# A change to a kernel

A Trainium2 kernel in Tile. Each change is traced through the code before it is run; then its result is given, and at the end why.

## The inputs

From the reference program:

~~~python
D_MODEL = 1024
BATCH = 1
SEQ = 1024
DEPTH = 1
CHUNK = 64
D_SSM = D_MODEL // 2
SSM_GROUP = 16
N_GROUPS = D_SSM // SSM_GROUP
STATE = 64
N_HEADS = 8
HEAD_DIM = 64
D_ATTN = N_HEADS * HEAD_DIM
D_IN = D_SSM + 3 * D_ATTN
D_FF = 4 * D_MODEL
Q_BLOCK = 128
EPS = 1e-6
DT_MIN = 1e-3
DT_MAX = 1e-1
kernel_name = "hybrid_s5_stickbreaking_gated_block"
_drawn_inputs = setup_inputs
def setup_inputs(seed: int = 0) -> dict:
    key = jax.random.key(seed)
    ks = jax.random.split(key, 22)
    f32 = jnp.float32
    def nrm(k, shape, scale):
        return jax.random.normal(k, shape, f32) * scale
    x = nrm(ks[0], (BATCH, SEQ, D_MODEL), 1.0)
    norm_mix = 1.0 + nrm(ks[1], (DEPTH, D_MODEL), 0.02)
    w_in = nrm(ks[2], (DEPTH, D_MODEL, D_IN), D_MODEL ** -0.5)
    A_re = -0.5 + nrm(ks[3], (DEPTH, N_GROUPS, STATE), 0.01)
    A_im = jnp.pi * jnp.arange(STATE, dtype=f32) + nrm(ks[4], (DEPTH, N_GROUPS, STATE), 0.01)
    log_dt = jax.random.uniform(ks[5], (DEPTH, N_GROUPS), f32, math.log(DT_MIN), math.log(DT_MAX))
    B_re = nrm(ks[6], (DEPTH, N_GROUPS, STATE, SSM_GROUP), (2 * SSM_GROUP) ** -0.5)
    B_im = nrm(ks[7], (DEPTH, N_GROUPS, STATE, SSM_GROUP), (2 * SSM_GROUP) ** -0.5)
    C_re = nrm(ks[8], (DEPTH, N_GROUPS, SSM_GROUP, STATE), STATE ** -0.5)
    C_im = nrm(ks[9], (DEPTH, N_GROUPS, SSM_GROUP, STATE), STATE ** -0.5)
    D_skip = nrm(ks[10], (DEPTH, D_SSM), 1.0)
    w_glu = nrm(ks[11], (DEPTH, D_SSM, D_SSM), D_SSM ** -0.5)
    b_glu = nrm(ks[12], (DEPTH, D_SSM), 0.02)
    w_up_ssm = nrm(ks[13], (DEPTH, D_SSM, D_MODEL), D_SSM ** -0.5)
    w_up_attn = nrm(ks[14], (DEPTH, D_ATTN, D_MODEL), D_ATTN ** -0.5)
    w_gate = nrm(ks[15], (DEPTH, D_MODEL, 2 * D_MODEL), D_MODEL ** -0.5)
    b_gate = nrm(ks[16], (DEPTH, 2 * D_MODEL), 0.02)
    w_out = nrm(ks[17], (DEPTH, D_MODEL, D_MODEL), D_MODEL ** -0.5)
    norm_mlp = 1.0 + nrm(ks[18], (DEPTH, D_MODEL), 0.02)
    w_ff1 = nrm(ks[19], (DEPTH, D_MODEL, D_FF), D_MODEL ** -0.5)
    w_ff2 = nrm(ks[20], (DEPTH, D_FF, D_MODEL), D_FF ** -0.5)
    norm_final = 1.0 + nrm(ks[21], (D_MODEL,), 0.02)
    return {"x": x, "norm_mix": norm_mix, "w_in": w_in, "A_re": A_re, "A_im": A_im,
            "log_dt": log_dt, "B_re": B_re, "B_im": B_im, "C_re": C_re, "C_im": C_im,
            "D_skip": D_skip, "w_glu": w_glu, "b_glu": b_glu, "w_up_ssm": w_up_ssm,
            "w_up_attn": w_up_attn, "w_gate": w_gate, "b_gate": b_gate, "w_out": w_out,
            "norm_mlp": norm_mlp, "w_ff1": w_ff1, "w_ff2": w_ff2, "norm_final": norm_final}
def setup_inputs(seed=0):
    import zlib
    import numpy as np
    out = dict(_drawn_inputs(seed))
    spreads = {}
    factors = {'norm_mix': 5.266,
     'A_re': 200.0,
     'A_im': 79.128,
     'log_dt': 81.368,
     'B_re': 157.36,
     'B_im': 155.744,
     'C_re': 155.568,
     'C_im': 160.472,
     'b_glu': 29.336,
     'b_gate': 8.0,
     'norm_mlp': 3.335,
     'norm_final': 21.186}
    for name, (base, spread) in spreads.items():
        noise = np.random.default_rng([zlib.crc32(name.encode()), seed]).standard_normal(out[name].shape)
        drawn = base * np.exp(spread * noise) if base else spread * noise
        out[name] = __import__('jax').numpy.asarray(drawn.astype(out[name].dtype))
    for name, factor in factors.items():
        out[name] = (out[name] * factor).astype(out[name].dtype)
    return out
~~~

## The kernel

This version passes the check below. Parts that the changes do not touch are left out, as marked.

~~~python
import math
from contextlib import ExitStack
import concourse.bass as bass
import concourse.tile as tile
from concourse import mybir
from concourse._compat import with_exitstack
F32 = mybir.dt.float32
F32R = mybir.dt.float32r
BF16 = mybir.dt.bfloat16
I32 = mybir.dt.int32
AF = mybir.ActivationFunctionType
ALU = mybir.AluOpType
PSUM = bass.MemoryType.PSUM
P = 128
T = 1024
D = 1024
KB = D // P
TB = T // P
NH = 8
GP = 16
L = 8
EPS = 1e-6
MASKED = -1.0e30
MAGIC = 12582912.0
GATES = list(range(16))
PLAIN = 1
BEFORE_Y = 18
SUMS_EACH = 3
BESIDE_Y = 4
LOADS = [(2, 3), (6, 0)]
ONACT = ()
TLO = (0, 1, 2, 3)
TTAG = ("raw", "q", "raw", "q")
ADDG = (1,)
SUMG = (3, 5, 6, 7)
SQA = (0, 2, 3, 4, 6)
LOV = (3,)
BETWEEN = ["", "", "", "", "0", "1", "2", "3"]
WOV = ()
WOR = ["raw", "raw", "raw", "q", "raw", "q", "raw", "q"]
WOA = (0, 1)
WOAT = (5, 6)
MGG = ()
LAGS = (6, 7)
SLOTS = {"raw": 2, "w": 6, "q": 3, "h": 8, "a": 24, "e": 6, "t": 2}
BANKS = {"mm": 2, "z": 3, "tr": 2, "av": 1}
@with_exitstack
def layer_kernel(ctx: ExitStack, tc: tile.TileContext, a, out):
    nc = tc.nc
    V, G, S, PE = nc.vector, nc.gpsimd, nc.scalar, nc.tensor
    cp = ctx.enter_context(tc.tile_pool(name="const", bufs=1))
    sb = ctx.enter_context(tc.tile_pool(name="slots", bufs=1))
    pp = ctx.enter_context(tc.tile_pool(name="psum", bufs=1, space=PSUM))
    dp = ctx.enter_context(tc.tile_pool(name="dram", bufs=1, space=bass.MemoryType.DRAM))
    count = [0]
    def stored(x, queue):
        count[0] += 1
        d = dp.tile([P, 1024], F32, tag=f"dram{count[0]}", name=f"dram{count[0]}")
        queue.dma_start(d, x)
        return d
    def load(src, tag):
        x = slot(tag)
        nc.sync.dma_start(x, src)
        return x
    def slot(tag, dtype=F32, cols=1024):
        count[0] += 1
        return sb.tile([P, cols], dtype, tag=tag, bufs=SLOTS[tag], name=f"{tag}{count[0]}")
    def bank(tag, dtype=F32):
        count[0] += 1
        return pp.tile([P, 512], dtype, tag=tag, bufs=BANKS[tag], name=f"{tag}{count[0]}")
    def f32(x):
        return x.bitcast(F32)
    iext = cp.tile([P, 15, 16], F32, name="iext")
    G.memset(iext, 0.0)
    G.affine_select(out=iext[:, 0:8, :].rearrange("p a b -> p (a b)"),
                    in_=iext[:, 0:8, :].rearrange("p a b -> p (a b)"),
                    compare_op=ALU.not_equal, fill=1.0, base=0, pattern=[[-1, P]], channel_multiplier=1)
    iflat = iext.rearrange("p a b -> p (a b)")
    ident = iflat[:, 0:P]
    identb = cp.tile([P, P], BF16, name="identb")
    V.tensor_copy(identb, ident)
    maskb = cp.tile([P, P], BF16, name="maskb")
    G.memset(maskb, 0.0)
    G.affine_select(out=maskb, in_=maskb, compare_op=ALU.is_gt, fill=MASKED, base=0, pattern=[[-1, P]],
                    channel_multiplier=1)
    vec = cp.tile([P, 36], F32, name="vec")
    ones = cp.tile([P, 1], F32, name="ones")
    V.memset(ones, 1.0)
    S.activation(ones, ones, AF.Sqrt)
    def load_w(src, tag="w"):
        return split_w(load(src, "raw"), tag)
    def split_w(raw, tag="w"):
        hi, lo = slot(tag, F32R), slot(tag, F32R)
        S.activation(hi, raw, AF.Copy)
        G.tensor_tensor(lo, raw, f32(hi), op=ALU.subtract)
        return hi, lo
    def ts(o, x, s1, op0, s2=None, op1=None, eng=None):
        if op1 is None:
            (eng or V).tensor_scalar(o, x, s1, None, op0=op0)
        else:
            (eng or V).tensor_scalar(o, x, s1, s2, op0=op0, op1=op1)
    def tt(o, x, y, op, eng=None):
        (eng or V).tensor_tensor(o, x, y, op=op)
    def stt(o, x, s, y, op0, op1):
        V.scalar_tensor_tensor(o, x, s, y, op0=op0, op1=op1)
    def mm3(ps, lh, rh, first, last, step=None):
        PE.matmul(ps, lhsT=lh[0], rhs=rh[0], start=first, stop=False)
        if step:
            step()
        PE.matmul(ps, lhsT=lh[0], rhs=rh[1], start=False, stop=False)
        if step:
            step()
        PE.matmul(ps, lhsT=lh[1], rhs=rh[0], start=False, stop=last)
    def at(x, *idx):
        return tuple(y[idx] for y in x)
    def project_T(wt, act, nkb, half, tag, off=0):
        ps = bank(tag)
        ht = slice(half * 512, half * 512 + 512)
        for kb in range(nkb):
            ws = slice(off + kb * P, off + kb * P + P)
            mm3(ps, at(wt, slice(None), ws), at(act[kb], slice(None), ht), kb == 0, kb == nkb - 1)
        return ps
    stat = cp.tile([P, 8, 8], F32, name="stat")
    def rstd_of(tb, n):
        ss, m, s, y, t = (stat[:, i, tb:tb + n] for i in range(5))
        V.tensor_scalar(m, ss, 1.0 / D, EPS, op0=ALU.mult, op1=ALU.add)
        S.activation(s, m, AF.Sqrt)
        V.reciprocal(y, s)
        V.tensor_tensor(t, y, y, op=ALU.mult)
        V.tensor_tensor(t, t, m, op=ALU.mult)
        V.tensor_scalar(t, t, -0.5, 1.5, op0=ALU.mult, op1=ALU.add)
        V.tensor_tensor(y, y, t, op=ALU.mult)
        return y
    def square_sum(nat, tb, junk, on_act):
        ss = stat[:, 0, tb:tb + 1]
        if on_act:
            S.activation(junk, nat, AF.Square, accum_out=ss)
        else:
            V.scalar_tensor_tensor(junk, nat, 1.0, nat, op0=ALU.mult, op1=ALU.mult, accum_out=ss)
    def normed(nat, tb, tag):
        ys = [slot(tag) for _ in nat]
        for i, (x, y) in enumerate(zip(nat, ys)):
            square_sum(x, tb + i, y, i == 0 or tb % 4 == 0)
        r = rstd_of(tb, len(nat))
        for i, (x, y) in enumerate(zip(nat, ys)):
            V.tensor_scalar(y, x, r[:, i:i + 1], None, op0=ALU.mult)
        return ys
    def transposed(ys, tb, write, pairs=((0, 1), (2, 3), (4, 5), (6, 7))):
        n = len(ys)
        for kbs in pairs:
            ps = bank("tr")
            for j in range(2):
                for i in range(n):
                    PE.transpose(ps[:, (n * j + i) * P:(n * j + i + 1) * P], ys[i][:, kbs[j] * P:(kbs[j] + 1) * P],
                                 ident)
            write(kbs, tb, [ps[:, j * n * P:(j + 1) * n * P] for j in range(2)])
    def gain(gcol, kb):
        return vec[:, gcol + kb:gcol + kb + 1]
    def split_into(dst, gcol):
        def write(kbs, tb, parts):
            for kb, pj in zip(kbs, parts):
                hi, lo = dst(kb, tb)
                S.activation(hi, pj, AF.Copy, scale=gain(gcol, kb))
                V.scalar_tensor_tensor(lo, pj, gain(gcol, kb), f32(hi), op0=ALU.mult, op1=ALU.subtract)
        return write
# ... lines 166 to 169 left out
    def load_in(n):
        for tb in range(len(xs), len(xs) + n):
            xs.append(load(a["x"][tb * P:(tb + 1) * P, :], "e" if tb < 6 else "t"))
    for n, m in LOADS:
        load_in(n)
        for j in range(len(raw_w), len(raw_w) + m):
            raw_w.append(load(a["wqkv"][4 * j], "raw" if j < 2 else "q"))
    nc.sync.dma_start(sm[:, 0:48], a["ssm_v"])
    last_norm = [None]
    def norm_in(tb):
        for i in range(2):
            square_sum(xs[tb + i], tb + i, slot("w"), tb + i in SQA)
        r = rstd_of(tb, 2)
        for i in range(2):
            last_norm[0] = V.tensor_scalar(xs[tb + i], xs[tb + i], r[:, i:i + 1], None, op0=ALU.mult)
    def turn_in(kb, tb, n):
        ps = bank(("tr", "tr", "z", "z", "av")[kb % 5])[:, 0:n * P]
        for i in range(n):
            PE.transpose(ps[:, i * P:(i + 1) * P], xs[tb + i][:, kb * P:(kb + 1) * P], ident)
        hi, lo = at(uT[kb], slice(None), slice(tb * P, (tb + n) * P))
        S.activation(hi, ps, AF.Copy, scale=gain(0, kb))
        V.scalar_tensor_tensor(lo, ps, gain(0, kb), f32(hi), op0=ALU.mult, op1=ALU.subtract)
    norm_in(0)
    w_of = [(slot("a", F32R), slot("a", F32R)) for _ in range(3)]
    for (hi, lo), x in zip(w_of, raw_w):
        S.activation(hi, x, AF.Copy)
    for o in range(0, 1024, 256):
        for (hi, lo), x in zip(w_of, raw_w):
            tt(lo[:, o:o + 256], x[:, o:o + 256], f32(hi[:, o:o + 256]), ALU.subtract, G)
    raw_w = w_of
    raws = [slot("q") for _ in range(3)]
    def raw_out(r, ps, half):
        S.activation(r[:, half * 512:half * 512 + 512], ps, AF.Copy)
    ps = [bank("mm"), bank("mm"), bank("z")]
    for tb in (0, 2):
# ... lines 205 to 207 left out
        for kb in range(KB):
            for p, wt in zip(ps, raw_w):
                ws = slice(kb * P, kb * P + P)
                mm3(p[:, tk], at(wt, slice(None), ws), at(uT[kb], slice(None), tk), kb == 0, kb == KB - 1)
        if tb == 0:
            norm_in(2)
    for r, p in zip(raws, ps):
        raw_out(r, p, 0)
    norm_in(4)
# ... lines 217 to 220 left out
    raw_of = {}
    for j, (r, wt) in enumerate(zip(raws, raw_w)):
        raw_out(r, project_T(wt, uT, KB, 1, "mm"), 1)
        raw_of[j, 0] = stored(r, nc.sync)
    nc.sync.dma_start(pk, a["ssm_bc"])
    gates = {}
    for m in GATES[0:PLAIN]:
        wt, g = load_w(a["wgate"][m], "a"), slot("raw")
        for half in range(2):
            ps = project_T(wt, uT, KB, half, "mm")
# ... lines 231 to 235 left out
    def small(n=1):
        i = nsm[0]
        nsm[0] += n
        x = sm[:, i * 16:(i + n) * 16]
        return x if n == 1 else x.rearrange("p (n c) -> p n c", n=n)
    with tc.issue_after(last_norm[0].ins):
        pv = small(3)
        lre, lim, ldt = pv[:, 0], pv[:, 1], pv[:, 2]
        def rounded(x, scale):
            n = small()
            ts(n, x, scale, ALU.mult)
            ts(n, n, MAGIC, ALU.add)
            ts(n, n, MAGIC, ALU.subtract)
            return n
        def horner(z, coef):
            q = small()
            ts(q, z, coef[-1], ALU.mult)
            for c in coef[-2::-1]:
                stt(q, q, c, z, ALU.add, ALU.mult)
            return q
        def exp_parts(x):
            xc = small()
            ts(xc, x, -88.0, ALU.max, 89.0, ALU.min)
            n = rounded(xc, 1.4426950408889634)
            r = small()
# ... lines 261 to 275 left out
        dt, _ = exp_parts(ldt)
# ... lines 277 to 293 left out
        cm1, st = small(), small()
# ... lines 295 to 303 left out
        def set_im(l, writer):
            writer(apm[:, l, 1])
            ts(apm[:, l, 0], apm[:, l, 1], -1.0, ALU.mult)
        set_im(0, lambda o: tt(o, er, st, ALU.mult))
        wi = apm[:, 0, 1]
        for l in range(1, 10):
# ... lines 310 to 312 left out
            tt(pr[l], t1, t2, ALU.subtract)
            set_im(l, lambda o: stt(o, ar, 2.0, ai, ALU.mult, ALU.mult))
        den, cfr, cfi = small(), small(), small()
        tt(t1, lre, lre, ALU.mult)
# ... lines 317 to 340 left out
    def bc(x, q, n):
        return x[:, q * 4:q * 4 + 4].unsqueeze(2).unsqueeze(3).to_broadcast([P, 4, n, 16])
    def tmps(n, second):
        w = 4 * n * 16
        o = 512 if second else 0
        return [tmp[:, o + i * w:o + (i + 1) * w].rearrange("p (g n c) -> p g n c", g=4, n=n) for i in range(2)]
    def cmul(dr, di, sr, si, ar, ai, n, conj):
        ta, tb = tmps(n, conj)
        tt(ta, sr, ar, ALU.mult)
        tt(tb, si, ai, ALU.mult)
        tt(dr, ta, tb, ALU.add if conj else ALU.subtract)
        tt(ta, si, ar, ALU.mult)
        tt(tb, sr, ai, ALU.mult)
        tt(di, ta, tb, ALU.subtract if conj else ALU.add)
    aqs = []
    for q in range(4):
# ... lines 357 to 361 left out
        for l in range(3):
            n = 1 << l
            src, dst = slice(8 - n, 8), slice(8 - 2 * n, 8 - n)
            cmul(av[:, 0, :, dst], av[:, 1, :, dst], av[:, 0, :, src], av[:, 1, :, src],
                 bc(pr[l], q, n), bc(apm[:, l, 1], q, n), n, False)
        aqs.append(aq.rearrange("p (r g x) -> p r g x", r=2, g=4))
    for q in range(4):
        gq = slice(q * 4, q * 4 + 4)
        cq = slot("raw")
        cv = cq.rearrange("p (g r s c) -> p g r s c", r=2, g=4, s=L)
        cmul(cv[:, :, 0, 0:1], cv[:, :, 1, 0:1], c_re[:, gq].unsqueeze(2), c_im[:, gq].unsqueeze(2),
             bc(pr[0], q, 1), bc(apm[:, 0, 0], q, 1), 1, True)
        ts(cv[:, :, 1, 0:1], cv[:, :, 1, 0:1], -1.0, ALU.mult)
        for l in range(3):
            n = 1 << l
            src, dst = slice(0, n), slice(n, 2 * n)
            cmul(cv[:, :, 0, dst], cv[:, :, 1, dst], cv[:, :, 0, src], cv[:, :, 1, src],
                 bc(pr[l], q, n), bc(apm[:, l, 1], q, n), n, True)
        cst.append(stored(cq, nc.sync))
    def state_weights(q):
        bq = slot("e")
        for gh in range(2):
            ps = bank("tr")
            for i in range(2):
                for r in range(2):
                    j = i * 2 + r
                    PE.transpose(ps[:, j * P:(j + 1) * P], aqs[q][:, r, gh * 2 + i], ident)
            S.activation(bq[:, gh * 512:(gh + 1) * 512], ps, AF.Copy)
        bst.append(bq.rearrange("p (g r x) -> p g r x", g=4, r=2))
    cb2 = cbd.rearrange("p (g r x) -> p g r x", g=GP, r=2)
    kc = dsk
    def lag(i):
        g, r = i // 2, i % 2
        PE.matmul(lag_ps[:, g * 32:g * 32 + 32], lhsT=aqs[g // 4][:, r, g % 4], rhs=cb2[:, g, r],
                  start=r == 0, stop=r == 1)
# ... lines 397 to 399 left out
    for s in range(L):
        ps = bank("mm")
        for kb in range(KB):
            step = (lambda: lag(next(lags))) if s in LAGS else None
            mm3(ps, at(uT[kb], slice(None), slice(s, T, L)),
                at(wss[kb // 2], slice(None), slice((kb % 2) * 512, (kb % 2) * 512 + 512)), kb == 0, kb == KB - 1, step)
        for j in range(4):
            o = uq[j].rearrange("p (g s c) -> p s g c", g=8, s=L)[:, s]
# ... lines 408 to 413 left out
    for q in range(4):
        x = slot("t")
        for gh in range(2):
# ... lines 417 to 419 left out
            S.activation(x[:, gh * 512:(gh + 1) * 512], ps, AF.Copy)
        xq.append(stored(x, nc.sync))
        s = slot("e")
        sv = s.rearrange("p (r g k) -> p r g k", r=2, g=4)
        V.memset(sv[:, :, :, 0:1], 0.0)
        for r in range(2):
# ... lines 426 to 430 left out
            S.activation(sv[:, r, :, 1:P], ps.rearrange("p (g k) -> p g k", g=4)[:, :, 0:P - 1], AF.Copy)
        sq.append(s)
    lh, rh = slice(0, 512), slice(512, 1024)
    u_of = {n: [at(uT[k + 4 * (n > 1)], slice(None), rh if n == 3 else lh) for k in range(4)] for n in (1, 2, 3)}
    u_of.update({n: [None] * 4 for n in (4, 5, 6, 7)})
    def differences(k):
# ... lines 437 to 443 left out
        for n, x, tag in ((6, g[:, rh], "hwwa"), (7, f[:, rh], "hwwa"), (4, g[:, lh], "hwwq"), (5, f[:, lh], "")):
            if n == 5:
                hi, lo = at(uT[k], slice(None), rh)
            else:
                x2 = slot(tag[k], F32R)
# ... lines 449 to 452 left out
    def pipelined(items, ahead):
        for i in range(len(items) + ahead):
            if i < len(items):
                items[i][0]()
            if i >= ahead:
                items[i - ahead][1]()
                yield
    def projected(blocks):
        st = {}
        src = [a["wgate"][p] if j == "g" else a["wqkv"][4 * j + p] for j, p in blocks]
        def keep(i):
            (j, p), r = blocks[i], st["r"][i]
            if j == "g":
                S.activation(r, r, AF.Sigmoid, bias=vec[:, 16 + p:17 + p])
                gates[p] = stored(r, nc.sync)
            else:
                raw_of[j, p] = stored(r, nc.sync)
        def operands(n):
            if n == 1:
                st["a"] = [load(x, "raw") for x in src]
            a11, a12, a21, a22 = (x[:, o] for x in st["a"] for o in (lh, rh))
            if n == 5:
                st["s"] = slot("a")
                tt(st["s"][:, lh], a21, a22, ALU.add, G if 5 in SUMG else V)
                tt(st["s"][:, rh], st["s"][:, lh], a11, ALU.subtract, G if 6 in SUMG else V)
            if "s" in st:
                s, t = st["s"][:, lh], st["s"][:, rh]
                if n == 7:
                    tt(s, a11, a21, ALU.subtract, G if 7 in SUMG else V)
                elif n == 3:
                    tt(t, a12, t, ALU.subtract, G if 3 in SUMG else V)
            x = a11 if n == 1 else a12 if n == 2 else a22 if n == 4 else s if n in (5, 7) else t
            w = slot("a", F32R)
            S.activation(w[:, lh], x, AF.Copy)
            tt(w[:, rh], x, f32(w[:, lh]), ALU.subtract, V if n in LOV else G)
            st[n] = w
        def product(n):
            ps, w = bank("mm"), st[n]
            for kb in range(4):
                ks = slice(kb * P, kb * P + P)
                mm3(ps, (w[:, lh][:, ks], w[:, rh][:, ks]), u_of[n][kb], kb == 0, kb == 3)
            if n == 1:
                st["r"] = [slot("a"), slot("a")]
            (c11, c12), (c21, c22) = ((r[:, lh], r[:, rh]) for r in st["r"])
            if n == 1:
                S.activation(c21, ps, AF.Copy)
            elif n == 2:
                tt(c11, ps, c21, ALU.add)
            elif n == 5:
                S.activation(c22, ps, AF.Copy)
            elif n == 6:
                tt(c12, ps, c21, ALU.add)
            elif n == 7:
                tt(c21, ps, c12, ALU.add)
                tt(c12, c12, c22, ALU.add, G if 0 in ADDG else V)
                tt(c22, c22, c21, ALU.add, G if 1 in ADDG else V)
            elif n == 3:
                tt(c12, ps, c12, ALU.add)
                keep(0)
            elif n == 4:
                tt(c21, ps, c21, ALU.add)
                keep(1)
        return [(lambda n=n: operands(n), lambda n=n: product(n)) for n in (1, 2, 5, 6, 7, 3, 4)]
    for k in (3, 0, 1, 2):
        differences(k)
    def prefix_sums():
        for l, first in [(l, (2 << l) - 1) for l in range(7)] + [(l, (3 << l) - 1) for l in range(5, -1, -1)]:
            n = (P - 1 - first) // (2 << l) + 1
            gap = 2 << l
            for q in range(4):
                sv = sq[q].rearrange("p (r g k) -> p r g k", r=2, g=4)
                dst = sv[:, :, :, first:first + (n - 1) * gap + 1:gap]
                src0 = first - (1 << l)
                src = sv[:, :, :, src0:src0 + (n - 1) * gap + 1:gap]
                ta, tb = (tree[q % 2][:, i * 8 * n:(i + 1) * 8 * n].rearrange("p (r g k) -> p r g k", r=2, g=4)
# ... lines 528 to 535 left out
    def ssm_y(q):
        c, x, tq = load(cst[q], "h"), load(xq[q], "h"), slot("h")
        tv = tq.rearrange("p (g t c) -> p t g c", g=8, t=L)
        for tb in range(2):
# ... lines 540 to 563 left out
        S.activation(w, w, AF.Sigmoid, scale=2.0 * math.sqrt(2.0 / math.pi) * 0.044715)
# ... lines 565 to 567 left out
        for th in range(2):
# ... lines 569 to 571 left out
            S.activation(rv[:, th * 4:th * 4 + 4], ps.rearrange("p (t k) -> p t k", t=4), AF.Copy)
        yT.append(stored(r, nc.sync))
    rest = [(j, p) for p in range(1, 4) for j in range(3)] + [("g", m) for m in GATES[PLAIN:]]
    fill = pipelined([x for i in range(0, len(rest), 2) for x in projected(rest[i:i + 2])], 2)
    left = len(rest) // 2 * 7 - BEFORE_Y - 4 * BESIDE_Y
    tree = [slot("t"), slot("t")]
    sums = prefix_sums()
    for n in range(BEFORE_Y):
        next(fill)
        for _ in range(SUMS_EACH):
            next(sums, None)
    for _ in sums:
        pass
    for q in range(4):
        ssm_y(q)
        for _ in range(BESIDE_Y):
            next(fill)
    def split(x, tag):
        hi, lo = slot(tag, F32R), slot(tag, F32R)
        S.activation(hi, x, AF.Copy)
        V.tensor_tensor(lo, x, f32(hi), op=ALU.subtract)
        return hi, lo
    ya, heads, coming_in = [], {}, {}
    half_of = [slice(0, 64), slice(64, 128)]
    def head_in(p):
        coming_in[p] = [load(raw_of[j, p], tag) for j, tag in enumerate("hhq")]
    def converted(p):
        q, k, v = coming_in[p]
        vt = slot("h")
        for th in range(2):
            ps = bank("tr")
            for i in range(4):
                j = th * 4 + i
                PE.transpose(ps[:, i * P:(i + 1) * P], v[:, j * P:(j + 1) * P], ident)
            S.activation(vt[:, th * 512:(th + 1) * 512], ps, AF.Copy)
        heads[p] = q, k, vt
    def weights(p, i, ws):
        q, k, _ = heads[p]
# ... lines 610 to 614 left out
        for e in range(2):
            if nch == 1:
                x = slot("e")
                bf.append((x[:, 0:512], x[:, 512:1024]))
            else:
                bf.append((slot("e"), slot("e")))
        for j in range(nch):
            ks = slice(j * cw, (j + 1) * cw)
            last = j == nch - 1
            ps = [bank("z") for _ in range(2)]
            for e, rows in enumerate(half_of):
                PE.matmul(ps[e][:, 0:cw], lhsT=q[rows, it], rhs=k[rows, ks], start=True, stop=not last)
            if last:
# ... lines 628 to 634 left out
        for b, f in bf:
            fr = f[:, 0:wid][:, ::-1]
            V.tensor_tensor_scan(fr, fr, fr, 1.0, op0=ALU.mult, op1=ALU.bypass)
            tt(b[:, 0:wid - 1], b[:, 0:wid - 1], f[:, 1:wid], ALU.mult, V)
            ws.append(b)
        yield
    sums_of, turns = [None], [0, None]
    def attended(p, i, ws):
        vt = heads[p][2]
        wts = {}
        def turned(jp):
            blocks = [(j, e) for j in range(2 * jp, min(2 * jp + 2, i + 1)) for e in range(2)]
            ps = bank("tr")
            for n, (j, e) in enumerate(blocks):
                PE.transpose(ps[:, n * P:(n + 1) * P], ws[e][:, j * P:(j + 1) * P], ident)
            w = len(blocks) * P
            if turns[0] % 2 == 0:
                turns[1] = slot("t")
            wt = turns[1][:, turns[0] % 2 * 512:turns[0] % 2 * 512 + 512]
            turns[0] += 1
            S.activation(wt[:, 0:w], ps[:, 0:w], AF.Copy)
            wts[jp] = wt
        def product(jp):
            if jp == 0 and i % 4 == 0:
                sums_of[0] = bank("av")
            o, wt = sums_of[0][:, i % 4 * P:(i % 4 + 1) * P], wts[jp]
            for n, j in enumerate(range(2 * jp, min(2 * jp + 2, i + 1))):
                for e, rows in enumerate(half_of):
                    PE.matmul(o[rows], lhsT=vt[:, j * P + e * 64:j * P + e * 64 + 64],
                              rhs=wt[:, (2 * n + e) * P:(2 * n + e + 1) * P], start=j == 0, stop=j == i)
            if jp == i // 2 and i % 4 == 3:
                if i == 3:
                    ya.append(slot("q"))
                S.activation(ya[p][:, i // 4 * 512:i // 4 * 512 + 512], sums_of[0], AF.Copy)
                if p < 3 and i == 7:
                    ya[p] = stored(ya[p], nc.sync)
        return [(lambda jp=jp: turned(jp), lambda jp=jp: product(jp)) for jp in range(i // 2 + 1)]
    units = [(p, i) for p in range(4) for i in range(TB)]
    head_in(0)
    converted(0)
    ws = []
    for _ in weights(0, 0, ws):
        pass
    late = None
    for k, (p, i) in enumerate(units):
        if i == 4 and p < 3:
            head_in(p + 1)
        if i == 7 and p < 3:
            converted(p + 1)
        ws_next = []
        coming = weights(*units[k + 1], ws_next) if k + 1 < len(units) else iter(())
        next(coming, None)
        steps = attended(p, i, ws)
        here = left * (k + 1) // len(units) - left * k // len(units)
        for n, (turned, product) in enumerate(steps):
            turned()
            for _ in range(here * (n + 1) // len(steps) - here * n // len(steps)):
                next(fill, None)
            if late:
                late()
            late = product
            next(coming, None)
        for _ in coming:
# ... lines 698 to 700 left out
    for _ in fill:
        pass
    def gated(fb, y, wup, m, tag):
        if fb % 2 == 0:
            ups[0] = load_w(a[wup][fb // 2])
        g, o = load(gates[m], "q"), slot(tag)
        for half in range(2):
            ht = slice(half * 512, half * 512 + 512)
            pu = project_T(ups[0], y, 4, half, "z", off=(fb % 2) * 512)
            tt(o[:, ht], pu, g[:, ht], ALU.mult)
        return o
    ups = [None]
    yT = [load(y, "a") for y in yT]
    ysp = [split(x, "a") for x in yT]
    sig = []
    for m in range(4):
# ... lines 717 to 719 left out
        for half in range(2):
            ht = slice(half * 512, half * 512 + 512)
            ps = project_T(wt, ysp, 4, half, "mm", off=(m % 2) * 512)
            S.activation(o[:, ht], ps, AF.Sigmoid, bias=vec[:, 32 + m:33 + m])
        sig.append(o)
    ys = []
    for m in range(4):
        tt(sig[m], sig[m], yT[m], ALU.mult)
        ys.append(split(sig[m], "h"))
    yap = [split(load(x, "t") if p < 3 else x, "a") for p, x in enumerate(ya)]
    m1 = [gated(fb, ys, "wups", fb, "e" if fb < 4 else "a") for fb in range(KB)]
    wo, mg = [], []
    def load_wo(kb):
        raw = load(a["wout"][kb], WOR[kb])
        wo.append([slot("a" if kb in WOA else "w", F32R), slot("a", F32R)])
        for fh, x in enumerate(wo[kb]):
            y = raw[:, fh * 512:fh * 512 + 512]
            S.activation(x[:, 0:512], y, AF.Copy)
            tt(x[:, 512:1024], y, f32(x[:, 0:512]), ALU.subtract, V if kb in WOV else G)
    for fb in range(KB):
        o = gated(fb, yap, "wupa", KB + fb, "q")
        tt(o, o, m1[fb], ALU.add, G if fb in MGG else V)
        mg.append([])
        for half, tag in ((0, "eeeeeett"[fb]), (1, "a")):
            x, y = slot(tag, F32R), o[:, half * 512:half * 512 + 512]
            S.activation(x[:, 0:512], y, AF.Copy)
            tt(x[:, 512:1024], y, f32(x[:, 0:512]), ALU.subtract)
            mg[fb].append(x)
        for _ in range(WOAT.count(fb)):
            load_wo(len(wo))
    hs = []
    while len(wo) < KB:
        load_wo(len(wo))
    def load_x(tb, tag):
        x = slot(tag)
        nc.sync.dma_start(x, a["x"][tb * P:(tb + 1) * P, :])
        hs.append(x)
    def out_proj(tbs, steps={}, fhs=(0, 1), tags=("mm", "mm", "z", "z")):
        parts = [(tb, fh, bank(tag)) for (tb, fh), tag in zip([(tb, fh) for tb in tbs for fh in fhs], tags)]
        for kb in range(KB):
            for tb, fh, ps in parts:
                x, o, y = mg[kb][tb // 4], tb % 4 * P, wo[kb][fh]
                mm3(ps, (x[:, o:o + P], x[:, 512 + o:512 + o + P]), (y[:, 0:512], y[:, 512:1024]), kb == 0, kb == KB - 1)
            if kb in steps:
                steps[kb]()
        for tb, fh, ps in parts:
            o = hs[tb][:, fh * 512:fh * 512 + 512]
            tt(o, ps, o, ALU.add)
    NC = 16
    NS = 7
    cut = [slot("a" if kb < 6 else "h", F32R) for kb in range(KB)]
    b_of = {1: cut[0:4], 2: cut[4:8], 3: [], 4: [], 5: [], 6: [], 7: []}
    def halves(x, o, n=256):
        return x[:, o:o + n], x[:, 512 + o:512 + o + n]
    def first_half(tb):
        transposed(normed(hs[tb:tb + 2], tb, "q"), tb, split_into(lambda kb, t: halves(cut[kb], t * P), 8))
    def second_half(kbs, tb, parts):
        o, m = (tb - 4) * P, parts[0].shape[-1]
        k = kbs[0]
        if tb == 4:
            for i, n in enumerate((5, 7, 6, 3, 4)):
                b_of[n].append(slot("waaa"[k] if 5 * k + i < 16 else "te"[i % 2], F32R))
        f, t = slot("e"), slot("e")
        f4 = [f[:, i * m:i * m + m] for i in range(4)]
        t4 = [t[:, i * m:i * m + m] for i in range(4)]
        for i, j in ((0, k), (3, k + 4)):
            hi, lo = halves(cut[j], o, m)
            tt(f4[i], f32(hi), f32(lo), ALU.add, G)
        S.activation(f4[1], parts[0], AF.Copy, scale=gain(8, k))
        S.activation(f4[2], parts[1], AF.Copy, scale=gain(8, k + 4))
        tt(t[:, 0:2 * m], f[:, m:3 * m], f[:, 0:2 * m], ALU.subtract)
        tt(t4[2], f4[2], t4[0], ALU.subtract)
# ... lines 792 to 796 left out
    def load_ff1(c, j, tag=None):
        return load(a["wff1"][2 * c + j], tag or ("raw" if c % 2 == 0 else "e"))
    banks8 = ["z", "mm", "tr", "z", "mm", "tr", "z", "av"]
    nb = [0]
    def next_bank():
        nb[0] += 1
        return bank(banks8[nb[0] % 8])
    def ff1(c, raw, tag="q"):
        st = {}
        eng = V if c < 2 else G
        def sum_a(n):
            k1 = raw[0]
            a11, a12 = k1[:, lh], k1[:, rh]
            if n in (1, 2):
                return a11 if n == 1 else a12
            a21, a22 = raw[1][:, lh], raw[1][:, rh]
            if n == 4:
                return a22
# ... lines 815 to 817 left out
            if n == 5:
                tt(s, a21, a22, ALU.add, eng)
                tt(t, s, a11, ALU.subtract, eng)
            elif n == 7:
                tt(s, a11, a21, ALU.subtract, eng)
            elif n == 3:
                tt(t, a12, t, ALU.subtract, eng)
            return {5: s, 6: t, 7: s, 3: t}[n]
        def square(x, i):
            stt(x, x, 0.0, x, ALU.max, ALU.mult)
            hid[c][i] = stored(x, nc.scalar)
        def parts(n, tag="a"):
            x = sum_a(n)
            w = slot(tag, F32R)
            S.activation(w[:, lh], x, AF.Copy)
            tt(w[:, rh], x, f32(w[:, lh]), ALU.subtract, V if n in (1, 4) or c < 2 else G)
            st[n] = w
        def begin(n, tag_ps=None):
            st["ps", n] = bank(tag_ps) if tag_ps else next_bank()
        def step(n, kb):
            w, y = st[n], b_of[n][kb]
            ks = slice(kb * P, kb * P + P)
            mm3(st["ps", n], (w[:, lh][:, ks], w[:, rh][:, ks]), (y[:, lh], y[:, rh]), kb == 0, kb == 3)
        def finish(n):
# ... lines 842 to 844 left out
            if n == 5:
                st["r"].append(slot("q"))
            r1, r2 = st["r"][0], st["r"][-1]
            c11, c21, c12, c22 = r1[:, lh], r1[:, rh], r2[:, lh], r2[:, rh]
            if n == 1:
                S.activation(c11, ps, AF.Copy)
                S.activation(c21, ps, AF.Copy)
            elif n == 2:
                tt(c11, ps, c11, ALU.add)
            elif n == 5:
                S.activation(c22, ps, AF.Copy)
            elif n == 6:
                tt(c12, ps, c21, ALU.add)
            elif n == 7:
                tt(c21, ps, c12, ALU.add)
                tt(c12, c12, c22, ALU.add)
                tt(c22, c22, c21, ALU.add)
            elif n == 3:
                tt(c12, ps, c12, ALU.add)
                square(r2, 1)
            elif n == 4:
                tt(c21, ps, c21, ALU.add)
                square(r1, 0)
        def product(n, tag_ps=None):
            begin(n, tag_ps)
            for kb in range(4):
                step(n, kb)
            finish(n)
        return parts, product, begin, step, finish
    hid = [[None, None] for _ in range(NC)]
    for tb in range(6):
        load_x(tb, "h")
    ys = {}
    def rest():
        ys[4] = normed(hs[4:6], 4, "q")
        load_x(6, "a")
        load_x(7, "a")
    def second(tb, *ks):
        return lambda: transposed(ys[tb], tb, second_half, [(k, k + 4) for k in ks])
    out_proj((0, 1))
    out_proj((2, 3), {2: lambda: first_half(0)})
    f1 = [ff1(0, [load_ff1(0, j, "raw") for j in range(2)], "a")]
    out_proj((4, 5), {2: lambda: first_half(2)})
    for n, tag in ((1, "t"), (2, "t"), (5, "q"), (6, "e")):
        f1[0][0](n, tag)
    out_proj((6, 7), {0: rest}, (0,))
    raws = [load_ff1(1, 0, "w")]
    f1.append(ff1(1, raws, "a"))
    def more():
        second(4, 3)()
        for n in (1, 2):
            f1[1][0](n)
    out_proj((6, 7), {0: second(4, 0), 3: second(4, 1), 5: second(4, 2), 7: more}, (1,), ("z", "z"))
    ys[6] = normed(hs[6:8], 6, "q")
    f1[0][0](7)
    second(6, 0, 1)()
    second(6, 2, 3)()
    for c in range(2):
        for n in (1, 2):
            f1[c][1](n, ("mm", "z")[n - 1])
    raws.append(load_ff1(1, 1))
    for n, tag in ((5, "mm"), (6, "z"), (7, "z")):
        f1[0][2](n, tag)
    for kb in range(4):
        for n in (5, 6, 7):
            f1[0][3](n, kb)
    for n in (5, 6, 7):
        f1[0][4](n)
    def ff1_item(c, n):
        def operands():
            if c == len(f1):
                f1.append(ff1(c, [load_ff1(c, j) for j in range(2)]))
            f1[c][0](n)
        return operands, lambda: f1[c][1](n)
    for _ in pipelined([ff1_item(c, n) for c in range(NC) for n in ((3, 4), (5, 6, 7, 3, 4), (1, 2, 5, 6, 7, 3, 4))[min(c, 2)]], 2):
        pass
    def split_half(x, n, tag, eng):
        if n == 512:
            o = slot(tag, F32R)
            hi, lo = o[:, lh], o[:, rh]
        else:
            hi, lo = slot(tag, F32R), slot(tag, F32R)
        S.activation(hi, x, AF.Copy)
        eng.tensor_tensor(lo, x, f32(hi), op=ALU.subtract)
        return hi, lo
    accs = {n: [slot("a"), slot("a")] for n in (1, 5, 6)}
    def acc_of(n, r):
        if n in accs:
            return accs[n][r // 2][:, (r % 2) * 512:(r % 2) * 512 + 512]
        return {2: hs[r][:, lh], 3: hs[r][:, rh], 4: hs[4 + r][:, lh], 7: hs[4 + r][:, rh]}[n]
    def ff2(first, parts):
        sts = [{} for _ in parts]
        def sums(n, st, nk, qa, qb):
            a11, a12, a21, a22 = qa
            b11, b12, b21, b22 = qb
            if n == 5:
                x = [slot("raw" if nk == 2 else "q") for _ in range(2)]
                y = [slot("t") for _ in range(2)] if nk == 2 else x
                st["s"], st["t"] = (i[:, 0:nk * 512] for i in x)
                st["s3"], st["t3"] = (i[:, 1024 - nk * 512:] for i in y)
            if n in (1, 2):
                return {1: (a11, b11), 2: (a12, b21)}[n]
            if n == 7:
                s, t = st["s3"], st["t3"]
                tt(s, a11, a21, ALU.subtract)
                tt(t, b22, b12, ALU.subtract, G)
                return s, t
            s, t = st["s"], st["t"]
            if n == 5:
                tt(s, a21, a22, ALU.add)
                tt(t, b12, b11, ALU.subtract, G)
                return s, t
            if n == 6:
                tt(s, s, a11, ALU.subtract)
                tt(t, b22, t, ALU.subtract, G)
                return s, t
            if n == 3:
                tt(s, a12, s, ALU.subtract)
                return s, b22
            tt(t, b21, t, ALU.subtract, G)
            return a22, t
        ops = {}
        def operands(n):
            ops[n] = []
            for st, (nk, qa, qb) in zip(sts, parts):
                x, y = sums(n, st, nk, qa, qb)
                xa, yb = split_half(x, nk * 512, "w", V), split_half(y, nk * 512, "e", G)
                ops[n] += [(xa, yb, k * 512) for k in range(nk)]
        def product(n):
            for r in range(4):
                ps = next_bank()
                for i, (xa, yb, o) in enumerate(ops[n]):
                    mm3(ps, at(xa, slice(None), slice(o + r * P, o + (r + 1) * P)),
                        at(yb, slice(None), slice(o, o + 512)), i == 0, i == len(ops[n]) - 1)
                o = acc_of(n, r)
                if first and n in accs:
                    S.activation(o, ps, AF.Copy)
                else:
                    tt(o, ps, o, ALU.add)
        return operands, product
    def load_ff2(g):
        at_a, at_b = [hid[2 * g + j // 2][j % 2] for j in (0, 2, 1, 3)], [a["wff2"][4 * g + j] for j in range(4)]
        qa, qb = [None] * 4, [None] * 4
        for i, j in ((2, 1), (3, 0), (0, 3), (1, 2)):
            qa[i] = load(at_a[i], "a")
            qb[j] = load(at_b[j], "a")
        parts = [(2, qa, qb)]
        if g == NS - 1:
            ha, hb = (load(hid[NC - 2][j], "a") for j in range(2))
            w1, w2 = (load(a["wff2"][4 * NS + j], "a") for j in range(2))
            parts.append((1, [ha[:, lh], ha[:, rh], hb[:, lh], hb[:, rh]], [w1[:, lh], w1[:, rh], w2[:, lh], w2[:, rh]]))
        return parts
    for r in range(4):
        tt(acc_of(4, r), acc_of(4, r), acc_of(7, r), ALU.subtract)
    groups = []
    def ff2_item(g, n):
        def operands():
            while len(groups) < min(g + 2, NS):
                k = len(groups)
                groups.append(ff2(k == 0, load_ff2(k)))
            groups[g][0](n)
        return operands, lambda: groups[g][1](n)
    gf = slot("q")
    nc.sync.dma_start(gf, a["gfin"].partition_broadcast(P))
    last, wt = [], []
    def sums_of_products():
        for r in range(4):
            p1, p5, p6 = (acc_of(n, r) for n in (1, 5, 6))
            tt(p6, p6, p1, ALU.add)
            tt(acc_of(2, r), acc_of(2, r), p1, ALU.add, G)
            tt(p5, p5, p6, ALU.add)
            tt(p6, p6, acc_of(7, r), ALU.add)
            tt(acc_of(7, r), acc_of(7, r), p5, ALU.add)
            tt(acc_of(3, r), acc_of(3, r), p5, ALU.add, G)
            tt(acc_of(4, r), acc_of(4, r), p6, ALU.add)
    def last_parts():
        res = [load(hid[NC - 1][j], "a") for j in range(2)]
        wt.extend(load_w(a["wff2"][4 * NS + 2 + j], "e") for j in range(2))
        last.extend(split_half(x, 1024, "a", V) for x in res)
    steps = [ff2_item(g, n) for g in range(NS) for n in ((5, 1, 6, 3, 7, 2, 4) if g < NS - 1 else (5, 1, 6, 7, 3, 4, 2))]
    steps.insert(-3, (lambda: None, sums_of_products))
    for _ in pipelined(steps + [(last_parts, lambda: None)], 2):
        pass
    def scaled(tb, o, sums):
        h = hs[tb]
        m, s, y, t = (stat[:, 4 + i, tb:tb + 1] for i in range(4))
        ts(m, sums[0], 1.0 / D, ALU.mult, EPS, ALU.add)
        for x in sums[1:]:
            stt(m, x, 1.0 / D, m, ALU.mult, ALU.add)
        S.activation(s, m, AF.Sqrt)
        V.reciprocal(y, s)
        stt(t, y, y, m, ALU.mult, ALU.mult)
        ts(t, t, -0.5, ALU.mult, 1.5, ALU.add)
        tt(y, y, t, ALU.mult)
        S.activation(o[:, lh], h[:, lh], AF.Copy, scale=y)
        if tb in ONACT:
            S.activation(o[:, rh], h[:, rh], AF.Copy, scale=y)
        else:
            stt(o[:, rh], h[:, rh], y, gf[:, rh], ALU.mult, ALU.mult)
        nc.sync.dma_start(out[tb * P:(tb + 1) * P, lh], o[:, lh])
        nc.sync.dma_start(out[tb * P:(tb + 1) * P, rh], o[:, rh])
    for tb in (0, 4, 1, 5, 2, 6, 3, 7):
        o = slot("a")
        h = hs[tb]
        sums = []
        for f0, f1 in ((0, 512), (512, 1024)) if tb != 7 else ((0, 512), (512, 768), (768, 1024)):
            ft = slice(f0, f1)
            ps = next_bank()[:, 0:f1 - f0]
            for j in range(2):
                mm3(ps, at(last[tb // 4], slice(None), slice(j * 512 + tb % 4 * P, j * 512 + tb % 4 * P + P)),
                    at(wt[j], slice(None), ft), j == 0, j == 1)
            tt(h[:, ft], ps, h[:, ft], ALU.add)
            sums.append(stat[:, len(sums), tb:tb + 1])
            S.activation(o[:, ft], h[:, ft], AF.Square, accum_out=sums[-1])
            if f0 == 0 or tb in ONACT:
                tt(h[:, ft], h[:, ft], gf[:, ft], ALU.mult, G)
        scaled(tb, o, sums)
def lay(np, i):
    c = np.ascontiguousarray
    def tiles(w):
        k, m = w.shape
        return c(w.reshape(k // P, P, m // P, P).transpose(2, 1, 0, 3).reshape(m // P, P, k))
    def tiles2(w):
        t = tiles(w)
        return c(t.reshape(t.shape[0] // 2, 2, P, t.shape[2]).transpose(0, 2, 1, 3).reshape(t.shape[0] // 2, P, -1))
    def cols(v):
        return v.reshape(-1, P).T
    def pair(v):
        return v.reshape(GP, 2, 64, -1).transpose(1, 2, 0, 3).reshape(P, -1)
    w_in, w2 = i["w_in"][0], i["w_ff2"][0]
    ldt = np.broadcast_to(i["log_dt"][0][:, None], (32, 64))
    return {
        "x": c(i["x"][0]),
        "vec": c(np.concatenate([cols(i["norm_mix"][0]), cols(i["norm_mlp"][0]), cols(i["b_gate"][0]),
                                 cols(i["b_glu"][0])], 1)),
        "gfin": c(i["norm_final"].reshape(1, D)),
        "dskip": c(i["D_skip"][0].reshape(1, 512)),
        "ssm_v": c(np.concatenate([pair(i["A_re"][0]), pair(i["A_im"][0]), pair(ldt)], 1)),
        "ssm_bc": c(np.concatenate([pair(i["B_re"][0]), pair(i["B_im"][0]),
                                    pair(i["C_re"][0].transpose(0, 2, 1)),
                                    pair(i["C_im"][0].transpose(0, 2, 1))], 1)),
        "wssm": c(w_in[:, 0:512].reshape(4, 2, P, 512).transpose(0, 2, 1, 3).reshape(4, P, 1024)),
        "wqkv": tiles(w_in[:, 512:]),
        "wgate": tiles(i["w_gate"][0]),
        "wglu": tiles2(i["w_glu"][0]),
        "wups": tiles2(i["w_up_ssm"][0]),
        "wupa": tiles2(i["w_up_attn"][0]),
        "wout": c(i["w_out"][0].reshape(KB, P, D)),
        "wff1": tiles(i["w_ff1"][0]),
        "wff2": c(np.concatenate([w2[0:28 * P].reshape(7, 2, 2, P, 2, 512).transpose(0, 1, 4, 3, 2, 5)
                                  .reshape(28, P, D), w2[28 * P:].reshape(4, P, D)], 0)),
    }
def kernel(**inputs):
    import numpy as np
    import concourse.bacc as bacc
    from concourse.bass_utils import run_bass_kernel_spmd
    arrays = lay(np, {k: np.asarray(v) for k, v in inputs.items()})
    nc = bacc.Bacc("TRN2", target_bir_lowering=False, num_devices=1)
    aps = {k: nc.dram_tensor(k, list(v.shape), mybir.dt.from_np(v.dtype), kind="ExternalInput").ap()
           for k, v in arrays.items()}
    out = nc.dram_tensor("out", [T, D], F32, kind="ExternalOutput").ap()
    with tile.TileContext(nc) as tc:
        layer_kernel(tc, aps, out)
    r = run_bass_kernel_spmd(nc, [arrays], core_ids=[0])
    return r.results[0]["out"].reshape(1, T, D)
~~~

## The check

Each version is built for the chip and then run in the instruction-level simulator with its race detector on. The run must end, and the outputs must be finite and agree with the reference within bounds. A version can fail by a data race, a semaphore race, a deadlock, NaN or inf, wrong values, a read of memory that it has not written, or a refusal by the build. The simulator fills memory that was never written with NaN and refuses most reads of bytes that still belong to an earlier tile. Tile gives a tile its slot at its first write; tiles of one tag take their slots in the order in which the code first writes them, while other ready work may be reordered; a deadlock over slots is found when the kernel is built.

## Change 1, to the kernel above

~~~diff
--- before.py
+++ after.py
@@ -933,22 +933,19 @@
             return accs[n][r // 2][:, (r % 2) * 512:(r % 2) * 512 + 512]
         return {2: hs[r][:, lh], 3: hs[r][:, rh], 4: hs[4 + r][:, lh], 7: hs[4 + r][:, rh]}[n]
     def ff2(first, parts):
-        sts = [{} for _ in parts]
+        sts, banks = [{} for _ in parts], {}
         def sums(n, st, nk, qa, qb):
             a11, a12, a21, a22 = qa
             b11, b12, b21, b22 = qb
             if n == 5:
-                x = [slot("raw" if nk == 2 else "q") for _ in range(2)]
-                y = [slot("t") for _ in range(2)] if nk == 2 else x
-                st["s"], st["t"] = (i[:, 0:nk * 512] for i in x)
-                st["s3"], st["t3"] = (i[:, 1024 - nk * 512:] for i in y)
+                x = [slot("raw") for _ in range(2)] if nk == 2 else [slot("q")] * 2
+                st["s"], st["t"] = x[0][:, 0:nk * 512], x[1][:, 1024 - nk * 512:]
             if n in (1, 2):
                 return {1: (a11, b11), 2: (a12, b21)}[n]
             if n == 7:
-                s, t = st["s3"], st["t3"]
-                tt(s, a11, a21, ALU.subtract)
-                tt(t, b22, b12, ALU.subtract, G)
-                return s, t
+                tt(a21, a11, a21, ALU.subtract)
+                tt(b12, b22, b12, ALU.subtract, G)
+                return a21, b12
             s, t = st["s"], st["t"]
             if n == 5:
                 tt(s, a21, a22, ALU.add)
@@ -964,46 +961,55 @@
             tt(t, b21, t, ALU.subtract, G)
             return a22, t
         ops = {}
-        def operands(n):
-            ops[n] = []
-            for st, (nk, qa, qb) in zip(sts, parts):
-                x, y = sums(n, st, nk, qa, qb)
-                xa, yb = split_half(x, nk * 512, "w", V), split_half(y, nk * 512, "e", G)
-                ops[n] += [(xa, yb, k * 512) for k in range(nk)]
-        def product(n):
-            for r in range(4):
-                ps = next_bank()
-                for i, (xa, yb, o) in enumerate(ops[n]):
+        def operands(n, k):
+            nk, qa, qb = parts[k]
+            x, y = sums(n, sts[k], nk, qa, qb)
+            ops[n, k] = split_half(x, nk * 512, "w", V), split_half(y, nk * 512, "e", G)
+        def product(n, k):
+            xa, yb = ops[n, k]
+            if k == 0:
+                banks[n] = [next_bank() for _ in range(4)]
+            nk = parts[k][0]
+            for r, ps in enumerate(banks[n]):
+                for i in range(nk):
+                    o = i * 512
                     mm3(ps, at(xa, slice(None), slice(o + r * P, o + (r + 1) * P)),
-                        at(yb, slice(None), slice(o, o + 512)), i == 0, i == len(ops[n]) - 1)
-                o = acc_of(n, r)
-                if first and n in accs:
-                    S.activation(o, ps, AF.Copy)
-                else:
-                    tt(o, ps, o, ALU.add)
+                        at(yb, slice(None), slice(o, o + 512)), k == 0 and i == 0, k == len(parts) - 1 and i == nk - 1)
+                if k == len(parts) - 1:
+                    o = acc_of(n, r)
+                    if first and n in accs:
+                        S.activation(o, ps, AF.Copy)
+                    else:
+                        tt(o, ps, o, ALU.add)
         return operands, product
-    def load_ff2(g):
-        at_a, at_b = [hid[2 * g + j // 2][j % 2] for j in (0, 2, 1, 3)], [a["wff2"][4 * g + j] for j in range(4)]
-        qa, qb = [None] * 4, [None] * 4
-        for i, j in ((2, 1), (3, 0), (0, 3), (1, 2)):
-            qa[i] = load(at_a[i], "a")
-            qb[j] = load(at_b[j], "a")
-        parts = [(2, qa, qb)]
-        if g == NS - 1:
+    def load_ff2(gs):
+        srcs, parts = [], []
+        for g in gs:
+            parts.append((2, [None] * 4, [None] * 4))
+            srcs.append(([hid[2 * g + j // 2][j % 2] for j in (0, 2, 1, 3)], [a["wff2"][4 * g + j] for j in range(4)]))
+        for (i, j) in ((2, 1), (3, 0), (0, 3), (1, 2)):
+            for (_, qa, qb), (at_a, at_b) in zip(parts, srcs):
+                qa[i] = load(at_a[i], "a")
+                qb[j] = load(at_b[j], "a")
+        if gs[-1] == NS - 1:
             ha, hb = (load(hid[NC - 2][j], "a") for j in range(2))
             w1, w2 = (load(a["wff2"][4 * NS + j], "a") for j in range(2))
             parts.append((1, [ha[:, lh], ha[:, rh], hb[:, lh], hb[:, rh]], [w1[:, lh], w1[:, rh], w2[:, lh], w2[:, rh]]))
         return parts
     for r in range(4):
         tt(acc_of(4, r), acc_of(4, r), acc_of(7, r), ALU.subtract)
+    teams = [(0, 1), (2, 3), (4, 5), (6,)]
     groups = []
-    def ff2_item(g, n):
+    def come(g):
+        if len(groups) == g < len(teams):
+            groups.append(ff2(g == 0, load_ff2(teams[g])))
+    def ff2_item(g, n, k):
         def operands():
-            while len(groups) < min(g + 2, NS):
-                k = len(groups)
-                groups.append(ff2(k == 0, load_ff2(k)))
-            groups[g][0](n)
-        return operands, lambda: groups[g][1](n)
+            come(g)
+            groups[g][0](n, k)
+            if n == 7 and k == 1:
+                come(g + 1)
+        return operands, lambda: groups[g][1](n, k)
     gf = slot("q")
     nc.sync.dma_start(gf, a["gfin"].partition_broadcast(P))
     last, wt = [], []
@@ -1021,8 +1027,8 @@
         res = [load(hid[NC - 1][j], "a") for j in range(2)]
         wt.extend(load_w(a["wff2"][4 * NS + 2 + j], "e") for j in range(2))
         last.extend(split_half(x, 1024, "a", V) for x in res)
-    steps = [ff2_item(g, n) for g in range(NS) for n in ((5, 1, 6, 3, 7, 2, 4) if g < NS - 1 else (5, 1, 6, 7, 3, 4, 2))]
-    steps.insert(-3, (lambda: None, sums_of_products))
+    steps = [ff2_item(g, n, k) for g in range(len(teams)) for n in (5, 1, 6, 7, 3, 4, 2) for k in range(2)]
+    steps.insert(-6, (lambda: None, sums_of_products))
     for _ in pipelined(steps + [(last_parts, lambda: None)], 2):
         pass
     def scaled(tb, o, sums):
~~~

### Trace

1. Hunks, in order.
 - `ff2` gains a dict `banks`. `sums` takes `st["s"]` and `st["t"]` from two "raw" tiles when `nk == 2`, or from the two halves of one "q" tile otherwise. The "t"-tag tiles go.
 - n = 7 now writes in place into `a21` and `b12` (tag "a").
 - `operands(n, k)` and `product(n, k)` handle one part each. Four PSUM banks are held in `banks[n]` over both parts.
 - `load_ff2(gs)` loads a team of groups, 16 "a" tiles for a full team, in an interleaved order.
 - `teams = [(0, 1), (2, 3), (4, 5), (6,)]`; `come` issues the loads; `ff2_item(g, n, k)` replaces the old item.
 - `steps` runs 7 values of n times 2 parts per team; the sums item goes in at -6.
 - `SLOTS` and `BANKS` are untouched: "raw" 2, "w" 6, "q" 3, "a" 24, "e" 6, "t" 2.

2. Do all teams have two parts? Teams 0 to 2 append two `(2, ...)` entries. Team 3 has `gs = (6,)`, appends one, and `gs[-1] == NS - 1` adds the nk = 1 part. `range(2)` fits every team. Chunks 0..13 come from groups 0..6, chunk 14 from the half part and chunk 15 from `last_parts`. The contraction is complete.

3. PSUM. `banks[n] = [next_bank() for _ in range(4)]` is made at k = 0. Over the ring z, mm, tr, z, mm, tr, z, av, any four in a row hold at most two "z" and two of any other tag, within BANKS 3/2/2/1. The PE order as written is (5,0), (5,1), (1,0), (1,1), and so on, so in the code bank set n ends before set n+1 starts. Each bank takes one group: `start` only at k == 0 and i == 0 of its first matmul, `stop` only at k == 1 and the last i. Each has its own bank, so no other group's start clears its bits; the Trainium skill's PSUM page makes clearing cover a whole bank. In `product(n, 0)` nothing reads the bank; the readout waits for k == 1. This closes.

4. In-place n = 7: who reads `a21` and `b12` afterwards? The order is 5, 1, 6, 7, 3, 4, 2. Later n use a12, s, b22 (3), a22, b21, t (4), a12, b21 (2). None reads a21 or b12. The earlier readers are n = 5 only. In the half part, `a21 = hb[:, lh]` and `b12 = w1[:, rh]` are each disjoint from their neighbours. Values stay right.

5. Algebra of s and t: n = 5 gives a21+a22 and b12-b11; n = 6 gives s-a11 and b22-t; n = 3 gives a12-s; n = 4 gives b21-t. n = 7 does not touch s or t, so moving it before 3 is harmless. Both s and t are live from n = 5 to n = 3 (s) and n = 4 (t).

6. How many "raw" tiles are then live at once? In team 0 the items run (5,0), (5,1), (1,0), (1,1), (6,0), (6,1), (7,0), (7,1), (3,0), (3,1), (4,0), (4,1), (2,0), (2,1). Both parts have nk = 2.
 - (5,0): `x = [slot("raw") for _ in range(2)]`, call them R1 (s) and R2 (t), each 1024 columns wide. First writes: `tt(s, a21, a22, ALU.add)` and the gpsimd subtract.
 - (5,1): a different `st = sts[1]`, so two new tiles R3 and R4 with the same tag.
 - (6,0): `tt(s, s, a11, ALU.subtract)` reads and rewrites R1, and the gpsimd line does the same to R2.
 - (3,0) touches R1 again, and (4,0) touches R2.
 With `"raw": 2`, R1 and R2 take both slots at the latest once (5,0) has run. R3 needs one released. R1 is released only after its last accessor, the (3,0) subtract and the `split_half` that reads its result.

7. Can reordering rescue this, by running (6,0) and (3,0) ahead of (5,1)? The subtract of (6,0) itself makes no new tile, so it may go ahead once the (5,0) split has read R1. Its result must then be read by `split_half(x, nk * 512, "w", V)` of (6,0), which writes fresh "w" tiles. "w" tiles are first written in code order, and the w tiles of (5,1) come earlier in the code. These are written by `S.activation(hi, x, AF.Copy)` with x = R3, so they need R3 written. The circle:
 - R3's first write waits for R1's or R2's slot;
 - R1's release waits for the (6,0) split, since (3,0) overwrites R1 after that read;
 - the (6,0) split waits, by tag order in "w", for the (5,1) split;
 - the (5,1) split reads R3.
 The same circle holds for R2 through tag "e": the (5,1) `yb` split reads R4, and the (6,0) `yb` split reads R2 and comes later among "e" tiles. Neither raw slot can be freed.

8. Could R3 find a third slot? No: `bufs=SLOTS[tag]` gives 2, and the removed `slot("t")` pair was a different tag. In the kernel before the change a group held exactly two "raw" tiles and two "t" tiles, and one `operands(n)` call covered all its parts, so the next group's pair came after the last use of the former pair. The interleaving by k doubles the need to four without more slots. Earlier "raw" tiles from ff1 only end before this and add nothing.

9. Remaining places. "a": 6 accumulator tiles plus 16 loads make 22 of 24. The next team's loads follow `n == 7 and k == 1`; first in order are the a21/b12 replacements, whose old tiles end with the n = 7 splits. The next are a22/b11: b11 ends at n = 5 and a22 at n = 4, and operands n = 3, 4, 2 make no "a" tile, so they do not wait behind those loads. No circle shows there.

10. "w" and "e" hold 6, each item takes 2, and the lag of `pipelined(..., 2)` keeps three items' tiles, as 6 allows. Team 3's (5,1) uses `[slot("q")] * 2`, with s at 0:512 and t at 512:1024, disjoint; "q" has 3 slots, one held by `gf`. `steps.insert(-6, ...)` lands before (3,0) of team 3, after product (7,1), so accumulators 1, 5, 6 and 7 are complete when summed. The second half of the new code is sound.

11. Weighing. Values, PSUM and in-place writes close. The raw-slot circle of steps 6 and 7 is certain on every schedule: it rests on four live tiles against two slots plus tag order in "w" and "e". It arises during slot allocation, before any simulation, so no race or wrong value can be met first. The forecast is a deadlock over slots, reported while the kernel is built, at part 1 of n = 5 in team 0.

Verdict before the run: it deadlocks (chance of passing: 3 in 100).

### Result

The version deadlocked.

~~~text
DeadlockException: Deadlock detected!
Tile raw1478_9145 (needed by I-9147, InstTensorTensor from kernel.py::103) is waiting for a slot of tag 'raw' of pool 'slots' (bufs=2); all of that tag's slots are held by raw1472_9133, raw1473_9134.
If the tiles on a line above must be live at the same time, raise bufs= for their tag or give some of them another tag.
  line 1112, in kernel: with tile.TileContext(nc) as tc:
~~~

## Trying a fix

Step 6 found it: raw1472 and raw1473 are part 0's s and t, and raw1478 is part 1's s, a third against bufs=2. Part 1 takes the free "t" pair. Step 9 omits hs[6] and hs[7]; accs[6] must therefore precede the next loads, so `come` moves.

~~~diff
--- before.py
+++ after.py
@@ -939,5 +939,5 @@
             b11, b12, b21, b22 = qb
             if n == 5:
-                x = [slot("raw") for _ in range(2)] if nk == 2 else [slot("q")] * 2
+                x = [slot("raw" if st is sts[0] else "t") for _ in range(2)] if nk == 2 else [slot("q")] * 2
                 st["s"], st["t"] = x[0][:, 0:nk * 512], x[1][:, 1024 - nk * 512:]
             if n in (1, 2):
@@ -1008,5 +1008,5 @@
             come(g)
             groups[g][0](n, k)
-            if n == 7 and k == 1:
+            if n == 3 and k == 0:
                 come(g + 1)
         return operands, lambda: groups[g][1](n, k)
~~~

Each full part has its own pair: "raw" 2 and "t" 2. The "t" slots held by b_of are free after ff1. Tag "a" needs 16 loads, 2 hs and 6 accumulator tiles, exactly 24. With `come` in (3,0), product (6,1) writes accs[6] before the next 16 loads, which then wait only for team 0's splits. The full "a" tag is the remaining risk; values should hold. Chance of passing: 86 in 100.

The patched version passed the check.

The run confirms the two hunks together; neither ran alone, so the `come` hunk is not proven needed, and the patched version was not run on a chip. The first hunk cures the cycle. The second gives up one item of prefetch lead. Tag "q" would likely serve part 1 too, with two slots beside `gf`. The forecast's "wait only for team 0's splits" is false: a11 is last read by `tt(a21, a11, a21, ALU.subtract)`.

## Why change 1 failed

The deciding rule is stated with the check: tiles of one tag are first written in the order in which the code writes them. It keeps the splits of `(6,0)` behind those of `(5,1)` in tags "w" and "e", so running ahead frees no slot. The slot count comes from `SLOTS`. Before the change, one `operands(n)` call carried a single full part, so only one pair of "raw" tiles was live at a time.

On a chip. The build stops while the instructions are being ordered, so no program exists and nothing reaches a chip.

The trace in hindsight. Steps 6 and 7 decided it. The build's message names the "raw" tiles of that circle; its part through "w" and "e" is read from the code.

Step 9 is false: "6 accumulator tiles plus 16 loads make 22 of 24" leaves out `load_x(6, "a")` and `load_x(7, "a")`, live to the end, so the sum is 24 of 24. Its "b11 ends at n = 5" is false as well: `{1: (a11, b11), 2: (a12, b21)}[n]` reads b11 again at n = 1, which comes after n = 5. Step 10's "each item takes 2" does not hold for the half part, where `split_half` makes one tile for n = 512; the need there is smaller, so nothing rests on it.

Step 9's "No circle shows there" is likely false too, though no run tested it. The accumulators of n = 6 are first written in `product(6, 1)`, which `pipelined(..., 2)` issues after `operands(7, 1)` and its `come(1)`, so they queue behind 16 team-1 loads. Some of those wait for a12 and b21, read last at n = 2. The splits of n = 2 need "w" slots that the n = 3 matmuls free, and these need the n = 6 banks read out into the same accumulators. The patched version calls `come(g + 1)` one item later, at `(3,0)`, after `product(6, 1)`. Step 10's "The second half of the new code is sound" rests on the same reading.

To carry over. When a loop over parts is moved inside a loop over steps, count the tiles that each part carries from step to step against the tag's slots. Also find where each long-lived tile of a full tag is first written, relative to prefetched loads of that tag.
